# A change to a kernel

A Trainium2 kernel in raw Bass. Each change is traced through the code before it is run; then its result is given, and at the end why.

## The inputs

From the reference program:

~~~python
D_MODEL = 1024
BATCH = 1
SEQ = 512
DEPTH = 1
GRID_W = 64
CTX_LEN = 256
N_MIX_GROUPS = 4
D_GROUP = D_MODEL // N_MIX_GROUPS
D_MIX = N_MIX_GROUPS * D_GROUP
A_HEADS = 4
A_QK = 32
A_V = D_GROUP // A_HEADS
Q_BLOCK = 128
ROPE_BASE = 10000.0
B_HEADS = 4
B_DIM = D_GROUP // B_HEADS
WIN_R = 8
WIN_C = 16
POOL_SIZES = (2, 4, 8, 16)
POOL_CH = D_GROUP // len(POOL_SIZES)
HY_CH = D_GROUP
HY_ORDER = 2
HY_SHORT = 3
HY_BANDS = 16
HY_EMB = 1 + 2 * HY_BANDS
HY_HIDDEN = 64
HY_SIN_FREQ = 1.0
HY_MIN_DECAY = math.log(1e-2) / 1.5
HY_MAX_DECAY = math.log(1e-2) / 0.3
D_IN = 2 * A_HEADS * 2 * A_QK + A_HEADS * A_V + 3 * B_HEADS * B_DIM + D_GROUP + (HY_ORDER + 1) * HY_CH
N_EXPERTS = 16
N_EXPERT_GROUPS = 4
TOPK_GROUPS = 1
TOP_K = 2
D_EXPERT = 512
EPS = 1e-6
F32 = jnp.float32
ATTN_HEADS = 8
KV_HEADS = 2
Q_PER_KV = ATTN_HEADS // KV_HEADS
HEAD_DIM = 64
D_ATTN = ATTN_HEADS * HEAD_DIM
D_KV = KV_HEADS * HEAD_DIM
WINDOW = 128
BLOCK = 128
NUM_BUCKETS = 32
D_SSM = 512
def setup_inputs(seed=0):
    out = dict(first_inputs(seed))
    for name, value in second_inputs(seed + 1).items():
        if name != "x":
            out[name + "_2"] = value
    return out
def setup_inputs(seed=0):
    import zlib
    import numpy as np
    out = dict(_drawn_inputs(seed))
    spreads = {}
    factors = {'a_lambda': 8.0,
     'b_rpb': 8.0,
     'norm_gain_2': 8.0,
     'b_gate_2': 8.0,
     'attn_sink_2': 8.0,
     'rel_bias_table_2': 3.624,
     'ssm_a_re_2': 64.0,
     'ssm_a_im_2': 47.6,
     'ssm_log_dt_2': 49.744,
     'ssm_b_re_2': 64.0,
     'ssm_b_im_2': 64.0,
     'ssm_c_re_2': 64.0,
     'ssm_c_im_2': 64.0,
     'b_glu_2': 39.57}
    for name, (base, spread) in spreads.items():
        noise = np.random.default_rng([zlib.crc32(name.encode()), seed]).standard_normal(out[name].shape)
        drawn = base * np.exp(spread * noise) if base else spread * noise
        out[name] = jnp.asarray(drawn.astype(out[name].dtype))
    for name, factor in factors.items():
        out[name] = (out[name] * factor).astype(out[name].dtype)
    return out
~~~

## The kernel

This version passes the check below. Parts that the changes do not touch are left out, as marked.

~~~python
from contextlib import ExitStack
import math
import numpy as np
import concourse.bass as bass
from concourse import mybir
F32 = mybir.dt.float32
F32R = mybir.dt.float32r
ALU = mybir.AluOpType
ACT = mybir.ActivationFunctionType
AX_X = mybir.AxisListType.X
P = 128
D = 1024
KD = D // P
T = 512
C = 256
TC = T + C
QT = T // P
# ... lines 18 to 50 left out
for _name, _n in (("ada_b", 48), ("norm1_g", 8), ("norm2_g", 8), ("final_g", 8), ("c", 8), ("c_ctx", 8),
                  ("pool_scale", 2), ("short_w", 18), ("short_b", 6), ("hy_skip", 4), ("f_b1", 1), ("f_b2", 1),
# ... lines 53 to 63 left out
SLABS = ([("ada", j) for j in range(4)] + [("w_in", j) for j in (3, 4, 0, 1, 2)] + [("ada", j) for j in range(4, 12)]
         + [("w_out", j) for j in range(2)]
# ... lines 66 to 68 left out
def turns(a, n):
    yield from [("s", 0, c) for c in range(2 if a == "a" else 1)]
    for i in range(n + 1):
# ... lines 72 to 86 left out
        if a == "b" and i >= 7 and i % HEADS == 3:
            yield ("ot", i // HEADS - 1)
def unit_of(a, turn):
# ... lines 90 to 94 left out
    if kind == "ot_a":
        return ("a", "ot"), "act"
    if kind == "s" and a == "g":
        turn = turn[0:2]
    return (a, *turn), ("dve" if kind == "o" else "act")
def units_of_block_one():
# ... lines 101 to 106 left out
    u += [(("aq",), "act"), (("ak",), "act"), (("aq_rot",), "dve"), (("ak_rot",), "dve"), (("ak_ctx",), "act")]
    u += [(("av", 0), "act"), (("av", 1), "act"), (("bq",), "act"), (("bk",), "act"), (("bk_ctx",), "act")]
    u += [(("bv", 0), "act"), (("bv", 1), "act")]
    u += [(("u_tr", 0), "act")] + [(("fwd", 0, f), "dve") for f in range(QT)]
# ... lines 111 to 120 stand in the diff
class Units:
    def __init__(self, units):
        self.at, self.released = {}, {}
        self.order = [k for k, _ in units]
# ... lines 125 to 127 left out
        for n, (key, engine) in enumerate(units):
            self.at[key] = n
            count[engine] += 1
            self.released[key] = count[engine]
# ... lines 132 to 141 left out
GQ = GP // Q_SSM
CH = 16
# ... lines 144 to 157 left out
def enumerate_rounds(n):
    i = 0
    for turn in turns("g", n):
# ... lines 161 to 164 left out
        elif turn == ("s", 1, 0):
# ... lines 166 to 172 left out
    for i, turn in enumerate_rounds(n):
# ... lines 174 to 187 left out
def two_blocks(nc, xT_d, ctxT_d, slabs_d, vec_d, row_d, small_d, tab_d, bias_b_d, moe_d, g_bias_d, ssm_B_d,
               ssm_C_d, u_scr, y_scr, token_list, stream_rows, y_rows, out_d):
    U = Units(units_of_block_one() + units_after_moe())
    slab_at = {k: n for n, k in enumerate(SLABS)}
    with ExitStack() as ctx:
# ... lines 193 to 199 left out
        def sem(name):
            return ctx.enter_context(nc.semaphore(name))
        PS = ctx.enter_context(nc.psum_tensor("PS", [P, 2 * PSLOTS, 512], F32))
        xT = sb("xT", [P, KD, T])
# ... lines 204 to 208 left out
        ones = sb("ones", [P, P])
# ... lines 210 to 221 left out
        arena = sb("arena", [P, 26640 + 1056 + 512])
        mixT = hT[:, :, 0:T]
        def region(start, shape):
            n = int(np.prod(shape))
            assert start + n <= arena.shape[1], (start, shape)
            names = "abcd"[:len(shape)]
            flat = arena[:, start:start + n]
            if len(shape) == 1:
                return flat
            return flat.rearrange(f"p ({' '.join(names)}) -> p {' '.join(names)}",
                                  **{c: s for c, s in zip(names, shape)})
        R_FWD, R_INV, R_KS, R_HY, R_QKV = 0, 4096, 8192, 12288, 12288 + 6160
        R_POOL, R_TMP = R_QKV + 8192, R_QKV + 8192 + 1056
        fwd = region(R_FWD, [2, QT, 512])
        inv = region(R_INV, [2, QT, 512])
        filt = region(R_INV, [QT, 2, 2, HY])
        spec = region(R_KS, [QT, 2, 512])
        f_b3 = region(R_HY, [2, 2, HY])
        decay = region(R_HY + 1024, [QT, HY])
        z_emb = region(R_HY + 2048, [512])
        f_w = region(R_HY + 2560, [64 + 64 + 1024])[0:HY_HID]
# ... lines 243 to 248 stand in the diff
        hy_u = region(R_HY + 6 * (T + 2), [6, T])
        rope = region(R_INV, [2, T])
        rot = region(R_INV + 1024, [P])
        raw_qk = region(R_INV + 1152, [4, T])
        rope_t = region(R_INV + 1152 + 2048, [T])
        q_a = region(R_QKV, [2, T])
        k_a = region(R_QKV + 1024, [2, TC])
        v_a = region(R_QKV + 2560, [KT, 256])
        q_b = region(R_QKV + 4096, [2, T])
        k_b = region(R_QKV + 5120, [2, TC])
        v_b = region(R_QKV + 6656, [KT, 256])
        prob = region(R_FWD, [2, 2, TC])
        probT = region(R_FWD + 3072, [TC])
        ada_row = post[0:2].rearrange("p a b -> p (a b)")
        bias_b = region(R_INV, [HEADS, BIAS_ROWS * GRID_W])
        pool_u = region(R_POOL, [2, T + 2 * POOL_PAD])
        pool_s = region(R_KS, [2, 2, T + 2 * POOL_PAD])
        pool_d = region(R_KS + 2112, [2, T])
        pool_w = region(R_KS + 3136, [2, P])
        pool_inv = region(R_HY, [2, T])
# ... lines 269 to 274 stand in the diff
        taken = region(12288, [D])
        taken_T = region(13312, [KD, P])
        moe_gT = region(14336, [DE // P, P])
        moe_g = region(14848, [DE])
        moe_s = region(15360, [DE])
# ... lines 280 to 341 left out
        def rounded(x):
            return bass.AP(twin[x.tensor.name], x.offset, x.ap)
        def as_float(x):
            return rounded(x).bitcast(F32)
        def split_weights(key):
            name, m = key
            if name == "branch":
                n = ("mg", m // 4)
                w = slab(n).rearrange("p (b k c) -> p b k c", b=2, k=4)
                return n, [w[:, c, :, P * (m % 4):P * (m % 4) + P] for c in range(2)]
            n = ("g" if name == "gate" else "out2", m // 2)
            w = slab(n).rearrange("p (k c) -> p k c", k=KD)
# ... lines 354 to 356 left out
        def V(name, lo=0, hi=None):
            a, b = VEC[name]
            return vec[:, a + lo:(b if hi is None else a + hi)]
# ... lines 360 to 363 left out
        s_act_read = sem("s_act_read")
# ... lines 365 to 390 left out
        s_sq = sem("s_sq")
# ... lines 392 to 400 left out
        s_gate = sem("s_gate")
# ... lines 402 to 410 left out
        s_pool_d = sem("s_pool_d")
        s_x1 = sem("s_x1")
# ... lines 413 to 453 left out
        s_x3 = sem("s_x3")
        s_final = sem("s_final")
        s_out = sem("s_out")
        s_uscr = sem("s_uscr")
# ... lines 458 to 463 stand in the diff
        s_m_hi, s_m_lo = sem("s_m_hi"), sem("s_m_lo")
        s_ug = sem("s_ug")
        s_bc = sem("s_bc")
        s_prep = sem("s_prep")
# ... lines 468 to 471 left out
        def bank(key, half):
            return PS[:, 2 * U.slot(key) + half, :]
        def both(key):
            s = U.slot(key)
            return PS[:, 2 * s:2 * s + 2, :].rearrange("p a b -> p (a b)")
        def banks_free(eng, key):
            was = U.before(key)
            if was is not None:
                eng.wait_ge(s_act_read if U.by[was] == "act" else s_dve_read, U.released[was])
        def read(eng, key):
            eng.wait_ge(s_act_read if U.by[key] == "act" else s_dve_read, U.released[key])
        def filled(eng, key):
            eng.wait_ge(s_filled, U.full(key))
        def slab(key):
            n = slab_at[key]
            return ring[:, n % RING, :]
        def slab_here(eng, key):
            n = slab_at[key]
            eng.wait_ge(s_slab[n % RING], 16 * (n // RING + 1))
        last_unit = {**{("ada", j): ("ada", j) for j in range(12)}, ("w_in", 3): ("hy", 0), ("w_in", 4): ("hy", 2), ("w_in", 0): ("ak_ctx",),
                     ("w_in", 1): ("bq",), ("w_in", 2): ("bv", 1), ("w_out", 0): ("wo", 1), ("w_out", 1): ("wo", 3),
# ... lines 493 to 498 left out
        def _(sp):
# ... lines 500 to 513 left out
            sp.dma_start(arena[:, R_HY:R_HY + 1024], row_d[:, ROW["f_b3"][0]:]).then_inc(s_decay_in, 16)
# ... lines 515 to 519 left out
            sp.dma_start(xT[:], xT_d).then_inc(s_x, 16)
# ... lines 521 to 541 left out
            sp.dma_start(pool_w, small_d["pool_w"]).then_inc(s_pool_in, 16)
# ... lines 543 to 573 left out
            for h in range(GQA_HEADS):
# ... lines 575 to 579 left out
                if h % 2:
# ... lines 581 to 584 left out
                    for s in range(STEP):
                        rows = slice(CH * s, CH * s + CH)
# ... lines 587 to 605 left out
        def _(pool):
            nc.gpsimd.memset(ones[:], 1.0).then_inc(s_const, 1)
# ... lines 608 to 624 left out
            for level, half in enumerate((1, 1, 2, 4)):
# ... lines 626 to 636 left out
                rows = slice(64 * half_of, 64 * half_of + 64)
                nc.gpsimd.tensor_tensor(pool_d[rows, group, :], dst[rows, group, POOL_PAD:POOL_PAD + T],
                                        pool_inv[rows, group, :], ALU.mult).then_inc(s_pool, 1)
                n += 1
                pool.wait_ge(s_pool, n)
                nc.gpsimd.tensor_tensor(pool_d[rows, group, :], pool_d[rows, group, :],
                                        pool_u[rows, group, POOL_PAD:POOL_PAD + T], ALU.subtract).then_inc(s_pool_d, 1)
                pool.wait_ge(s_pool_d, level + 1)
# ... lines 645 to 686 left out
            for q in range(Q_SSM):
                pairs = slice(GQ * q, GQ * q + GQ)
# ... lines 689 to 710 left out
                for d in range(2):
# ... lines 712 to 733 left out
                    times(out[1], out[1], tmp, ALU.subtract)
                pool.sem_inc(s_prep, 1)
        @block.scalar
        def _(act):
# ... lines 738 to 743 left out
            nc.scalar.activation(silu_c[:, :, 0], V("c"), ACT.Silu).then_inc(s_silu, 1)
            nc.scalar.activation(silu_c[:, :, 1], V("c_ctx"), ACT.Silu).then_inc(s_silu, 1)
            def ada_copy(j):
# ... lines 747 to 749 left out
                nc.scalar.activation(ada_row, bank(("ada", j), 0)[0:2, :], ACT.Copy).then_inc(s_act_read, 1)
# ... lines 751 to 759 left out
            for t in range(QT):
# ... lines 761 to 763 left out
                nc.scalar.activation(filt[:, t], filt[:, t], ACT.Square).then_inc(s_filt_sq, 1)
            def spectrum(f):
                filled(act, ("spec", f))
                nc.scalar.activation(spec[:, f].rearrange("p a b -> p (a b)"), both(("spec", f)),
                                     ACT.Copy).then_inc(s_act_read, 1)
# ... lines 769 to 771 left out
            for k in range(KD):
                if k % 4 == 0:
                    spectrum(k // 4)
                nc.scalar.activation(sq[:, k, 0:T], xT[:, k], ACT.Square).then_inc(s_sq, 1)
                nc.scalar.activation(sq[:, k, T:TC], hT[:, k, T:TC], ACT.Square).then_inc(s_sq, 1)
# ... lines 777 to 786 left out
            def copy_unit(key, dst, src, scale=1.0):
                filled(act, key)
                nc.scalar.activation(dst, src, ACT.Copy, scale=scale).then_inc(s_act_read, 1)
            def two(key, n=512):
                s = U.slot(key)
# ... lines 792 to 799 left out
            for c in range(6):
                nc.scalar.activation(hy_u[:, c], hy_raw[:, c, 1:T + 1], ACT.Identity, bias=V("short_b", c, c + 1),
                                     scale=V("short_w", 6 + c, 7 + c)).then_inc(s_conv0, 1)
# ... lines 803 to 813 left out
            nc.scalar.activation(lam[:, 2:4], lam[:, 0:2], ACT.Exp).then_inc(s_lam_e, 1)
            def out_tr(a, qt):
                key = (a, "ot", qt)
                filled(act, key)
                first = 0 if a == "a" else 2
# ... lines 819 to 830 stand in the diff
                        act.wait_ge(s_max, j + 1)
                        if i >= 2:
                            filled(act, (a, "t", i - 2))
                        elif a == "b":
                            filled(act, ("a", "t", n - 2 + i))
                        nc.scalar.activation(prob[:, i % 2, c], both(key)[:, 0:TC], ACT.Exp,
                                             bias=stat[:, j % 8, 0:1], scale=A_SCALE if a == "a" else 1.0,
                                             accum_out=stat[:, j % 8, 1:2]).then_inc(s_act_read, 1)
                    elif turn[0] == "t":
# ... lines 840 to 842 left out
                        elif a == "b":
                            filled(act, ("a", "o", n - 1))
                        nc.scalar.activation(probT, both(key)[:, 0:TC], ACT.Copy).then_inc(s_act_read, 1)
                    elif turn[0] == "ada":
                        ada_copy(i)
                    elif turn[0] == "ot_a":
                        filled(act, key)
                        nc.scalar.activation(mixT[:, 0:2], both(key).rearrange("p (a b) -> p a b", a=2),
                                             ACT.Copy).then_inc(s_act_read, 1)
                    elif turn[0] == "ot":
                        out_tr(a, i)
                if a == "a":
# ... lines 855 to 868 stand in the diff
                nc.scalar.activation(hT[:, k, 0:T], hT[:, k, 0:T], ACT.Identity,
                                     bias=mod[:, 24 + k, 0:1]).then_inc(s_h, 1)
            read(act, ("router",))
            nc.scalar.activation(rt_score, rt_score, ACT.Exp).then_inc(s_exp_r, 1)
            for t in range(QT):
# ... lines 874 to 879 left out
            nc.scalar.activation(taken_flat, PS[:, 2:4, :].rearrange("p a b -> p (a b)"), ACT.Copy).then_inc(s_taken_T, 1)
            with act.Fori(0, tiles) as j:
# ... lines 882 to 884 left out
                nc.scalar.activation(taken_flat, PS[:, 2:4, :].rearrange("p a b -> p (a b)"),
                                     ACT.Copy).then_inc(s_taken_T, 1)
                act.wait_ge(s_moe_y, j + 1)
                act.wait_ge(s_rows, 16 * j + 16)
                nc.scalar.activation(y_tile[:, 0:512], PS[:, 6, :], ACT.Copy).then_inc(s_y_act, 1)
# ... lines 890 to 892 left out
            for j, key in enumerate((("n3",), ("n4",))):
                for k in range(KD):
                    act.wait_ge(s_x2, KD * j + k + 1)
                    nc.scalar.activation(sq[:, k, 0:T], xT[:, k], ACT.Square).then_inc(s_sq, 1)
                root(5 + j, rstd[:, 0:T])
            read(act, ("n4",))
            nc.scalar.activation(ssm_p[:, 9], V("log_dt"), ACT.Exp).then_inc(s_ssm_e, 1)
            act.wait_ge(s_ssm_a, 1)
            nc.scalar.activation(ssm_p[:, 9], ssm_p[:, 0], ACT.Exp).then_inc(s_ssm_e, 1)
            nc.scalar.activation(ssm_p[:, 10], ssm_p[:, 0], ACT.Exp, scale=float(STEP)).then_inc(s_ssm_e, 1)
# ... lines 903 to 909 left out
            nc.scalar.activation(k_g[:, 0], bank(key, 0), ACT.Copy)
            nc.scalar.activation(k_g[0:64, 1], bank(key, 0)[64:128], ACT.Copy)
            nc.scalar.activation(k_g[64:128, 1], bank(key, 0)[0:64], ACT.Copy)
            nc.scalar.activation(v_g.rearrange("p a b -> p (a b)"), bank(key, 1), ACT.Copy).then_inc(s_act_read, 1)
            for j in range(2):
                copy_unit(("u", j), u_T[:, 2 * j:2 * j + 2], two(("u", j)))
            for name, z in (("za", z_a), ("zs", z_s)):
                for j in range(2):
                    filled(act, (name, j))
                    nc.scalar.activation(z[:, 2 * j:2 * j + 2], two((name, j)), ACT.Silu).then_inc(s_act_read, 1)
            n = GQA_HEADS * QT
            def ssm_step(kind, q, j=None):
# ... lines 922 to 924 left out
                elif kind == "kern":
                    filled(act, key)
                    for g2 in range(2):
                        ins = nc.scalar.activation(
                            ssm_K[0:CH].rearrange("p (a b) c -> p a b c", b=2)[:, 2 * j:2 * j + 2, g2],
                            bank(key, g2)[0:CH, 0:2 * LAGS * CH].rearrange("p (a c) -> p a c", a=2), ACT.Copy)
                    ins.then_inc(s_act_read, 1)
                elif kind == "sv":
# ... lines 933 to 935 left out
                    for r in range(2):
                        src = bank(key, r).rearrange("p (a k) -> p a k", k=NCH)
                        nc.scalar.activation(ssm_V[:, r, 0:GQ], src[:, 0:GQ], ACT.Copy)
                        ins = nc.scalar.activation(ssm_V[:, r, GQ:, ::-1], src[:, GQ:], ACT.Copy)
                    ins.then_inc(s_act_read, 1)
                else:
                    filled(act, key)
                    for g2 in range(2):
                        for a_ in range(2):
                            dst = hT[:, 2 * q + a_, T:TC].rearrange("p (b g k) -> p b g k", b=2, g=2)[:, :, g2]
                            src = bank(key, g2)[:, 2 * NCH * a_:2 * NCH * a_ + 2 * NCH].rearrange("p (b k) -> p b k", b=2)
                            ins = nc.scalar.activation(dst, src, ACT.Copy)
                    ins.then_inc(s_act_read, 1)
            for round_, turn in enumerate_rounds(n):
# ... lines 950 to 956 left out
                if turn[0] == "s":
# ... lines 958 to 963 left out
                    nc.scalar.activation(g_prob[:, i % 2, 0:cols], bank(key, 0)[:, 0:cols], ACT.Exp,
                                         bias=stat[:, i % 8, 0:1], accum_out=stat[:, i % 8, 1:2]).then_inc(s_act_read, 1)
                elif turn[0] == "t":
# ... lines 967 to 969 left out
                    nc.scalar.activation(g_probT.rearrange("p a b -> p (a b)")[:, 0:cols], bank(key, 0)[:, 0:cols],
                                         ACT.Copy).then_inc(s_act_read, 1)
            def gate(m):
# ... lines 973 to 979 left out
                ins.then_inc(s_act_read, 1)
            def high(n):
                key, whole = split_weights(SPLIT[n])
                slab_here(act, key)
                for c, w in enumerate(whole):
# ... lines 985 to 989 left out
                    nc.scalar.activation(rounded(w_hi[:, c, 0:w.shape[1]]), w, ACT.Copy).then_inc(s_w_hi, 1)
            filled(act, ("sy", Q_SSM - 1))
            for k in range(KD):
                nc.scalar.activation(rounded(h_hi[:, k]), hT[:, k, 0:T], ACT.Copy).then_inc(s_h_hi, 1)
            high(0)
            high(1)
            for c in range(3):
                nc.scalar.activation(rounded(z_hi[c]), z_a[:, c], ACT.Copy).then_inc(s_z_hi, 1)
# ... lines 998 to 1003 left out
            for j in range(2):
# ... lines 1005 to 1009 left out
                ins.then_inc(s_act_read, 1)
            for c in range(4):
                act.wait_ge(s_ssm_out, c + 1)
                if c == 0:
                    nc.scalar.activation(rounded(z_hi[3]), z_a[:, 3], ACT.Copy).then_inc(s_z_hi, 1)
                nc.scalar.activation(rounded(u_hi[:, c]), u_T[:, c], ACT.Copy).then_inc(s_u_hi, 1)
            def merged_high(m):
                act.wait_ge(s_merged, m + 1)
                nc.scalar.activation(rounded(merged_hi[:, m]), merged[:, m], ACT.Copy).then_inc(s_m_hi, 1)
# ... lines 1019 to 1028 left out
            for k in range(KD):
                act.wait_ge(s_x3, k + 1)
                nc.scalar.activation(sq2[:, k], xT[:, k], ACT.Square).then_inc(s_sq, 1)
            root(7, rstd[:, 0:T])
        @block.vector
        def _(dve):
# ... lines 1035 to 1077 left out
            for t in range(QT):
# ... lines 1079 to 1081 left out
                nc.vector.tensor_tensor(even_odd[:, 1, t], filt[:, t, :, 0], filt[:, t, :, 1],
                                        ALU.subtract).then_inc(s_eo, 1)
# ... lines 1084 to 1139 left out
            def spectrum(o):
                for f in range(QT):
# ... lines 1142 to 1153 left out
                    then(nc.vector.tensor_tensor(hy_Y[:, f, 0], hy_Y[:, f, 0], hy_B[:, 1], ALU.subtract))
                    nc.vector.tensor_tensor(hy_Y[:, f, 1], hy_Y[:, f, 1], hy_B[:, 0], ALU.add).then_inc(s_spec, 1)
            def gated(o):
# ... lines 1157 to 1159 left out
                for c in range(2):
                    u = hy_u[:, 4 + c]
                    then(nc.vector.tensor_scalar(u, u, V("hy_skip", 2 * o + c, 2 * o + c + 1), None, ALU.mult))
# ... lines 1163 to 1170 left out
                    dst = u if o == 0 else mixT[:, 6 + c]
                    nc.vector.tensor_tensor(dst, hy_u[:, 2 * o + c], u, ALU.mult).then_inc(s_gate, 1)
# ... lines 1173 to 1175 left out
            then(nc.vector.tensor_tensor(lam[:, 4:5], lam[:, 3:4], lam[:, 2:3], ALU.subtract))
# ... lines 1177 to 1200 left out
            def output(a, i):
# ... lines 1202 to 1206 left out
                else:
                    dst = post[:, qt % 2, VD * h:VD * h + VD]
                    if h == 0 and qt >= 2:
                        filled(dve, (a, "ot", qt - 2))
# ... lines 1211 to 1221 left out
                nc.vector.tensor_scalar(o_root[:], o_root[:], 1.0 / VD, EPS, ALU.mult, ALU.add).then_inc(s_mean, 1)
            def norm_a():
                inverse(3, o_root[:])
                then(nc.vector.tensor_scalar(o_root[:], o_root[:], 1.0 - LAM_INIT, None, ALU.mult))
# ... lines 1226 to 1231 stand in the diff
                if i + 1 < n:
                    row_max("a", i + 1, 0, 2 * i + 2)
                if i < n:
                    combine(i)
# ... lines 1236 to 1241 left out
            then(nc.vector.scalar_tensor_tensor(out=gain2[:], in0=mod[:, 32:40, 0], scalar=1.0,
                                                in1=V("norm2_g"), op0=ALU.add, op1=ALU.mult))
            mean_a()
            row_max("b", 0, 0, 2 * n)
            for i in range(n + 1):
                if i + 1 < n:
                    row_max("b", i + 1, 0, 2 * n + i + 1)
                if i >= 1:
# ... lines 1250 to 1255 stand in the diff
                for c in range(2):
                    m = 2 * j + c
                    ins = nc.vector.scalar_tensor_tensor(out=xT[:, m], in0=bank(key, c), scalar=mod[:, 16 + m, 0:1],
                                                         in1=xT[:, m], op0=ALU.mult, op1=ALU.add)
# ... lines 1260 to 1267 left out
            for k in range(KD):
                nc.vector.scalar_tensor_tensor(out=hT[:, k, 0:T], in0=xT[:, k], scalar=gain2[:, k:k + 1],
# ... lines 1270 to 1276 left out
            nc.vector.tensor_tensor(rt_score, by_tile, rt_a[:, 0:QT, None].broadcast_to([P, QT, EXPERTS]),
                                    ALU.subtract).then_inc(s_dve_read, 1)
# ... lines 1279 to 1327 left out
            then(nc.vector.tensor_tensor_scan(rk_incl, ones[:, 0:EXPERTS], rk_n, 0.0, ALU.mult, ALU.add))
            then(nc.vector.tensor_tensor(rk_first, rk_incl, rk_n, ALU.subtract))
# ... lines 1330 to 1498 left out
            def g_out(i):
                key = ("g", "o", i)
                h, nb = i // QT, i % QT
                rows = slice(64 * (h % 2), 64 * (h % 2) + 64)
# ... lines 1503 to 1506 left out
                nc.vector.tensor_tensor(dst, bank(key, 0)[rows, 0:P], dst, ALU.mult).then_inc(s_dve_read, 1)
# ... lines 1508 to 1581 left out
            def low(n):
                _, whole = split_weights(SPLIT[n])
                for c, w in enumerate(whole):
                    dve.wait_ge(s_w_hi, 2 * n + c + 1)
                    nc.vector.tensor_tensor(rounded(w), w, as_float(w_hi[:, c, 0:w.shape[1]]), ALU.subtract).then_inc(s_w_lo, 1)
            for k in range(KD):
                dve.wait_ge(s_h_hi, k + 1)
                nc.vector.tensor_tensor(rounded(hT[:, k, 0:T]), hT[:, k, 0:T], as_float(h_hi[:, k]), ALU.subtract).then_inc(s_h_lo, 1)
            low(0)
            low(1)
            def z_low(c):
                dve.wait_ge(s_z_hi, c + 1)
                nc.vector.tensor_tensor(rounded(z_a[:, c]), z_a[:, c], as_float(z_hi[c]), ALU.subtract).then_inc(s_z_lo, 1)
# ... lines 1595 to 1613 left out
            for c in range(4):
                dve.wait_ge(s_u_hi, c + 1)
                nc.vector.tensor_tensor(rounded(u_T[:, c]), u_T[:, c], as_float(u_hi[:, c]), ALU.subtract).then_inc(s_u_lo, 1)
            def merged_low(m):
                dve.wait_ge(s_m_hi, m + 1)
                nc.vector.tensor_tensor(rounded(merged[:, m]), merged[:, m], as_float(merged_hi[:, m]), ALU.subtract).then_inc(s_m_lo, 1)
# ... lines 1620 to 1653 left out
        def _(pe):
            def start_unit(key):
                assert key == U.order[units_done[0]], (key, U.order[units_done[0]])
                units_done[0] += 1
                banks_free(pe, key)
            units_done = [0]
            def products(out, pairs, last=False):
                for n, (lhsT, rhs) in enumerate(pairs):
                    ins = nc.tensor.matmul(out, lhsT, rhs, start=(n == 0), stop=(n == len(pairs) - 1))
                if last:
                    ins.then_inc(s_filled, 1)
                return ins
# ... lines 1666 to 1692 left out
            for t in range(QT):
                key = ("f3", t)
                start_unit(key)
                for o in range(2):
                    products(bank(key, o), [(f_small[:, 1, P * t:P * t + P], f_w[:, 128 + 512 * o:640 + 512 * o])],
                             last=(o == 1))
# ... lines 1699 to 1706 left out
            def spectra(f):
                key = ("spec", f)
                start_unit(key)
                for cs in range(2):
                    products(bank(key, cs), [(fwd[:, cs, t, P * f:P * f + P],
                                              even_odd[:, cs, t].rearrange("p a b -> p (a b)")) for t in range(QT)],
                             last=(cs == 1))
# ... lines 1714 to 1719 left out
            for j in range(4):
                o, c = j // 2, j % 2
                products(bank(key, 0)[:, 2 * j:2 * j + 2],
                         [(filt[:, t, o, d, P * c:P * c + P], ones[:, 0:2]) for t in range(QT) for d in range(2)],
                         last=(j == 3))
            key = ("n1",)
            start_unit(key)
            for k in range(KD):
                pe.wait_ge(s_sq, 2 * k + 2)
# ... lines 1729 to 1733 left out
            def chunk(w, col, ctx_cols, out, last, first_time=False):
# ... lines 1735 to 1748 left out
            def tokens(name, w, col):
                for j in range(2):
# ... lines 1751 to 1753 left out
                    for t in tiles:
                        products(both(key)[:, 256 * (t % 4):256 * (t % 4) + 256],
                                 [(hT[:, k, P * t:P * t + P], w[:, k, col:col + 256]) for k in range(KD)],
                                 last=(t == tiles[-1]))
            def w_in(j):
                slab_here(pe, ("w_in", j))
                return slab(("w_in", j)).rearrange("p (k c) -> p k c", k=KD)
# ... lines 1761 to 1769 left out
            for name, at in (("aq", 0), ("ak", 2)):
# ... lines 1771 to 1775 left out
                for c in range(2):
                    products(bank(key, c), [(rot, raw_qk[:, at + c])], last=(c == 1))
# ... lines 1778 to 1785 left out
            def transform(o):
# ... lines 1787 to 1790 left out
                else:
                    pe.wait_ge(s_gate, 2)
# ... lines 1793 to 1797 left out
                for f in range(QT):
# ... lines 1799 to 1802 left out
                    for cs in range(2):
                        products(bank(key, 0)[:, HY * cs:HY * cs + HY],
                                 [(fwd[:, cs, t, P * f:P * f + P], hy_tm[:, t]) for t in range(QT)], last=(cs == 1))
            def inverse(o):
# ... lines 1807 to 1809 left out
                for c in range(2):
                    products(bank(key, c), [(hy_Y[:, f, cs, P * c:P * c + P], inv[:, cs, f])
                                            for cs in range(2) for f in range(QT)], last=(c == 1))
# ... lines 1813 to 1818 left out
            def scores(a, i, c):
# ... lines 1820 to 1826 left out
                rows = slice(lo, lo + (32 if a == "a" else 64))
                q, k = (q_a, k_a) if a == "a" else (q_b, k_b)
                products(bank(key, 0), [(q[rows, h // 2, P * qt:P * qt + P], k[rows, h // 2, 0:T])])
                products(bank(key, 1)[:, 0:C], [(q[rows, h // 2, P * qt:P * qt + P], k[rows, h // 2, T:TC])],
                         last=True)
            def out_tr(a, qt):
                key = (a, "ot", qt)
                start_unit(key)
                read(pe, ("b", "o", HEADS * qt + HEADS - 1))
                for c in range(2):
# ... lines 1837 to 1842 stand in the diff
                    if turn[0] == "s":
                        scores(a, turn[1], turn[2])
                    elif turn[0] == "t":
                        start_unit(key)
                        if a == "a":
# ... lines 1848 to 1853 left out
                    elif turn[0] == "o":
# ... lines 1855 to 1858 left out
                        products(bank(key, 0)[:, 0:VD],
                                 [(probT[:, P * t:P * t + P], v[:, t, VD * h:VD * h + VD]) for t in range(KT)], last=True)
                    elif turn[0] == "ada":
                        ada(i)
                    elif turn[0] == "ada_tr":
                        ada_tr(i)
                    elif turn[0] == "ot_a":
# ... lines 1866 to 1869 left out
                                ins = nc.tensor.transpose(bank(key, c)[:, P * t:P * t + P],
                                                          o_a[:, t, P * c:P * c + P], ident[:])
                        ins.then_inc(s_filled, 1)
                    else:
# ... lines 1874 to 1900 stand in the diff
            pe.wait_ge(s_router_in, 16)
            pe.wait_ge(s_h, 3 * KD)
            for t in range(QT):
                products(bank(key, 0)[:, EXPERTS * t:EXPERTS * t + EXPERTS],
                         [(hT[:, k, P * t:P * t + P], router_w[:, k]) for k in range(KD)], last=(t == QT - 1))
# ... lines 1906 to 1916 left out
            for t in range(QT):
                products(bank(key, 0)[:, EXPERTS * t:EXPERTS * t + EXPERTS],
                         [(ones[:], picked[:, b]) for b in range(t)] + [(rt_tab[:, 0:P], picked[:, t])])
            products(bank(key, 1)[:, 0:EXPERTS], [(ones[:], picked[:, t]) for t in range(QT)], last=True)
# ... lines 1921 to 1933 left out
            with pe.Fori(0, tiles) as j:
                pe.wait_ge(s_taken_T, j + 1)
                pe.wait_ge(s_moe_w[0], 16 * j + 16)
                products(PS[:, 0, :], [(taken_T[:, k], w1[:, k]) for k in range(KD)]).then_inc(s_w1x, 1)
                pe.wait_ge(s_moe_w[1], 16 * j + 16)
                products(PS[:, 1, :], [(taken_T[:, k], w3[:, k]) for k in range(KD)]).then_inc(s_w3x, 1)
# ... lines 1940 to 1947 left out
                for c in range(2):
                    ins = products(PS[:, 6 + c, :], [(moe_gT[:, k], w2[:, k, 512 * c:512 * c + 512]) for k in range(DE // P)])
# ... lines 1950 to 1960 left out
            def square_sums(key, x, first):
                start_unit(key)
                for k in range(KD):
                    pe.wait_ge(s_sq, first + k + 1)
                    ins = nc.tensor.matmul(bank(key, 0), ones[:], x[:, k, 0:T], start=(k == 0), stop=(k == KD - 1))
                ins.then_inc(s_filled, 1)
            square_sums(("n3",), sq, 3 * KD)
            square_sums(("n4",), sq, 4 * KD)
            pe.wait_ge(s_h2, KD)
            def features(key, parts):
                start_unit(key)
                for c, (w, col) in enumerate(parts):
                    products(bank(key, c), [(w[:, k, col:col + P], hT[:, k, 0:T]) for k in range(KD)],
                             last=(c == len(parts) - 1))
            def in2(j):
                slab_here(pe, ("in2", j))
                return slab(("in2", j)).rearrange("p (k c) -> p k c", k=KD)
# ... lines 1978 to 1983 left out
            products(bank(key, 0), [(w[:, k, 0:P], hT[:, k, 0:T]) for k in range(KD)])
            for t in range(QT):
                products(bank(key, 1)[:, P * t:P * t + P],
                         [(hT[:, k, P * t:P * t + P], w[:, k, P:2 * P]) for k in range(KD)], last=(t == QT - 1))
# ... lines 1988 to 2006 left out
            def ssm_kern(q, j):
# ... lines 2008 to 2012 left out
                for g2 in range(2):
                    rows = slice(64 * g2, 64 * g2 + 64)
# ... lines 2015 to 2027 left out
            def ssm_sv(q):
# ... lines 2029 to 2033 left out
                for r in range(2):
                    for dg in range(2 * GQ):
                        for g2 in range(2):
                            rows = slice(64 * g2, 64 * g2 + 64)
# ... lines 2038 to 2040 left out
            def ssm_sy(q):
# ... lines 2042 to 2046 left out
                for g2 in range(2):
                    rows = slice(64 * g2, 64 * g2 + 64)
# ... lines 2049 to 2057 left out
            def g_scores(i):
                key = ("g", "s", i)
                h, nb = i // QT, i % QT
                rows = slice(64 * (h % 2), 64 * (h % 2) + 64)
# ... lines 2062 to 2067 left out
            for round_, turn in enumerate_rounds(n):
# ... lines 2069 to 2085 left out
                else:
                    start_unit(key)
                    read(pe, ("g", "t", i))
                    rows = slice(64 * (h % 2), 64 * (h % 2) + 64)
# ... lines 2090 to 2092 left out
            def split_unit(n):
# ... lines 2094 to 2102 left out
                for c, w in enumerate(whole):
# ... lines 2104 to 2112 left out
                    pairs = []
                    for k in range(w.shape[1]):
                        w_h, w_l = rounded(w_hi[:, c, k]), rounded(w[:, k])
# ... lines 2116 to 2233 left out
    key = np.arange(GRID_W)
# ... lines 2235 to 2284 left out
~~~

## The check

Each version is built for the chip and then run in the instruction-level simulator with its race detector on. The run must end, and the outputs must be finite and agree with the reference within bounds. A version can fail by a data race, a semaphore race, a deadlock, NaN or inf, wrong values, a read of memory that it has not written, or a refusal by the build. The simulator fills memory that was never written with NaN and refuses most reads of bytes that still belong to an earlier tile.

## Change 1, to the kernel above

~~~diff
--- before.py
+++ after.py
@@ -111,10 +111,11 @@
     u += [(("inv", 0), "dve"), (("u_tr", 1), "act")] + [(("fwd", 1, f), "dve") for f in range(QT)]
     u += [(("inv", 1), "dve")]
     for a in ("a", "b"):
+        if a == "b":
+            u += [(("pm",), "act")]
         u += [unit_of(a, turn) for turn in turns(a, QT * HEADS)]
         if a == "b":
             u += [((a, "ot", QT - 1), "act")]
-    u += [(("pm",), "act")]
     u += [(("wo", j), "dve") for j in range(4)]
     u += [(("n2",), "dve"), (("router",), "dve")] + [(("h_tr", t), "act") for t in range(QT)] + [(("rank",), "dve")]
     return u
@@ -243,6 +244,7 @@
         f_small = region(R_HY + 3712, [2, T])[0:HY_HID]
         even_odd = region(R_QKV, [2, QT, 2, HY])
         sq = region(R_HY, [KD, TC])
+        sq_wo = region(R_INV, [KD, T])
         hy_raw = region(R_HY, [6, T + 2])
         hy_tm = region(R_HY, [QT, HY])
         hy_Y = region(R_HY + 1024, [QT, 2, HY])
@@ -269,6 +271,11 @@
         hy_B = region(R_TMP, [2, HY])
         o_a = region(R_HY + 1024, [QT, 256])
         o_a2 = region(R_HY + 2048, [QT, 256])
+        mix_early = region(R_HY + 3072, [6, T])
+        mix_late = region(R_FWD, [2, T])
+        mix_hi = [mix_early[:, 0], mix_early[:, 1], mix_late[:, 0], mix_late[:, 1],
+                  mix_early[:, 2], mix_early[:, 3], mix_early[:, 4], mix_early[:, 5]]
+        wo_hi = [region(R_QKV + 4096 * j, [KD, 512]) for j in range(2)]
         h_rows = region(0, [QT, D])
         moe_y = region(0, [QT, D])
         moe_hi = region(8192, [QT, D])
@@ -458,6 +465,8 @@
         s_chunk = sem("s_chunk")
         s_w_hi = sem("s_w_hi")
         s_w_lo = sem("s_w_lo")
+        s_mix_hi, s_mix_lo = sem("s_mix_hi"), sem("s_mix_lo")
+        s_wo_hi, s_wo_lo = sem("s_wo_hi"), sem("s_wo_lo")
         s_h_hi, s_h_lo = sem("s_h_hi"), sem("s_h_lo")
         s_z_hi, s_z_lo = sem("s_z_hi"), sem("s_z_lo")
         s_u_hi, s_u_lo = sem("s_u_hi"), sem("s_u_lo")
@@ -819,12 +828,38 @@
                 nc.scalar.activation(mixT[:, first:first + 2, P * qt:P * qt + P],
                                      bank(key, 0)[:, 0:2 * P].rearrange("p (a b) -> p a b", a=2),
                                      ACT.Copy).then_inc(s_act_read, 1)
+            def mix_high(c):
+                nc.scalar.activation(rounded(mix_hi[c]), mixT[:, c], ACT.Copy).then_inc(s_mix_hi, 1)
+            def wo_high(j, chunk):
+                rows = slice(2 * chunk, 2 * chunk + 2)
+                w = slab(("w_out", j)).rearrange("p (k c) -> p k c", k=KD)
+                nc.scalar.activation(rounded(wo_hi[j][:, rows]), w[:, rows], ACT.Copy).then_inc(s_wo_hi, 1)
+            def pool_mix_out():
+                key = ("pm",)
+                filled(act, key)
+                for g in range(2):
+                    ins = nc.scalar.activation(mixT[:, 4 + g], bank(key, g), ACT.Copy, scale=V("pool_scale", g, g + 1))
+                ins.then_inc(s_act_read, 1)
             n = QT * HEADS
             for a in ("a", "b"):
                 base = 0 if a == "a" else 2 * n
+                if a == "b":
+                    pool_mix_out()
                 for turn in turns(a, n):
                     key, reader = unit_of(a, turn)
                     i = turn[-1]
+                    if a == "b" and turn[0] == "t" and i == 4:
+                        act.wait_ge(s_act_read, U.released[("a", "ot")])
+                        for c in (0, 1, 4):
+                            mix_high(c)
+                    elif a == "b" and turn[0] == "t" and i == 5:
+                        act.wait_ge(s_gate, 4)
+                        for c in (5, 6, 7):
+                            mix_high(c)
+                    elif a == "b" and turn[0] == "t" and 6 <= i <= 9:
+                        if i == 6:
+                            slab_here(act, ("w_out", 0))
+                        wo_high(0, i - 6)
                     if turn[0] == "s":
                         _, i, c = turn
                         j = base + (2 * i + c if a == "a" else i)
@@ -855,14 +890,15 @@
                     root(3, o_root[:])
                 else:
                     out_tr(a, QT - 1)
-            key = ("pm",)
-            filled(act, key)
-            for g in range(2):
-                ins = nc.scalar.activation(mixT[:, 4 + g], bank(key, g), ACT.Copy, scale=V("pool_scale", g, g + 1))
-            ins.then_inc(s_act_read, 1)
+            read(act, ("b", "ot", QT - 1))
+            for c in (2, 3):
+                mix_high(c)
+            slab_here(act, ("w_out", 1))
+            for chunk in range(4):
+                wo_high(1, chunk)
             for k in range(KD):
                 act.wait_ge(s_x1, k + 1)
-                nc.scalar.activation(sq[:, k, 0:T], xT[:, k], ACT.Square).then_inc(s_sq, 1)
+                nc.scalar.activation(sq_wo[:, k], xT[:, k], ACT.Square).then_inc(s_sq, 1)
             root(4, rstd[:, 0:T])
             for k in range(KD):
                 act.wait_ge(s_hmul, 2 * KD + k + 1)
@@ -1226,6 +1262,15 @@
                 then(nc.vector.tensor_tensor(oh, oh, o_root[:, :, None].broadcast_to([P, QT * HEADS, VD]), ALU.mult))
                 nc.vector.tensor_tensor(oh, oh, R("subln")[:, None, :].broadcast_to([P, QT * HEADS, VD]),
                                         ALU.mult).then_inc(s_o, 1)
+            def mix_low(c, m):
+                dve.wait_ge(s_mix_hi, m + 1)
+                nc.vector.tensor_tensor(rounded(mixT[:, c]), mixT[:, c], as_float(mix_hi[c]), ALU.subtract).then_inc(s_mix_lo, 1)
+            def wo_low(j, chunk):
+                rows = slice(2 * chunk, 2 * chunk + 2)
+                w = slab(("w_out", j)).rearrange("p (k c) -> p k c", k=KD)
+                dve.wait_ge(s_wo_hi, 4 * j + chunk + 1)
+                nc.vector.tensor_tensor(rounded(w[:, rows]), w[:, rows], as_float(wo_hi[j][:, rows]),
+                                        ALU.subtract).then_inc(s_wo_lo, 1)
             for c in range(2):
                 row_max("a", 0, c, c)
             for i in range(n + 1):
@@ -1250,6 +1295,18 @@
                     output("b", i - 1)
                 if i == 0:
                     norm_a()
+                if i == 6:
+                    for m, c in enumerate((0, 1, 4)):
+                        mix_low(c, m)
+                elif i == 7:
+                    for m, c in enumerate((5, 6, 7)):
+                        mix_low(c, 3 + m)
+                elif 8 <= i <= 11:
+                    wo_low(0, i - 8)
+            for m, c in enumerate((2, 3)):
+                mix_low(c, 6 + m)
+            for chunk in range(4):
+                wo_low(1, chunk)
             for j in range(4):
                 key = ("wo", j)
                 filled(dve, key)
@@ -1837,6 +1894,12 @@
                     ins = nc.tensor.transpose(bank(key, 0)[:, P * c:P * c + P], post[:, qt % 2, P * c:P * c + P], ident[:])
                 ins.then_inc(s_filled, 1)
             for a in ("a", "b"):
+                if a == "b":
+                    key = ("pm",)
+                    start_unit(key)
+                    pe.wait_ge(s_pool_d, 4)
+                    for g in range(2):
+                        products(bank(key, g), [(pool_w[:, g], pool_d[:, g])], last=(g == 1))
                 for turn in turns(a, n):
                     key, _ = unit_of(a, turn)
                     i = turn[-1]
@@ -1874,27 +1937,25 @@
                         out_tr(a, i)
                 if a == "b":
                     out_tr(a, QT - 1)
-            key = ("pm",)
-            start_unit(key)
-            pe.wait_ge(s_pool_d, 4)
-            for g in range(2):
-                products(bank(key, g), [(pool_w[:, g], pool_d[:, g])], last=(g == 1))
             for j in range(4):
                 key = ("wo", j)
                 start_unit(key)
                 if j == 0:
-                    read(pe, ("pm",))
-                    pe.wait_ge(s_gate, 4)
-                slab_here(pe, ("w_out", j // 2))
+                    pe.wait_ge(s_mix_lo, KD)
                 w = slab(("w_out", j // 2)).rearrange("p (k c) -> p k c", k=KD)
                 for c in range(2):
                     col = 256 * (j % 2) + P * c
-                    products(bank(key, c), [(w[:, k, col:col + P], mixT[:, k]) for k in range(KD)], last=(c == 1))
+                    pairs = []
+                    for k in range(KD):
+                        w_h, w_l = rounded(wo_hi[j // 2][:, k, col:col + P]), rounded(w[:, k, col:col + P])
+                        pairs += [(w_h, rounded(mix_hi[k])), (w_h, rounded(mixT[:, k])), (w_l, rounded(mix_hi[k]))]
+                    pe.wait_ge(s_wo_lo, 4 * (j // 2) + 4)
+                    products(bank(key, c), pairs, last=(c == 1))
             key = ("n2",)
             start_unit(key)
             for k in range(KD):
                 pe.wait_ge(s_sq, 2 * KD + k + 1)
-                ins = nc.tensor.matmul(bank(key, 0), ones[:], sq[:, k, 0:T], start=(k == 0), stop=(k == KD - 1))
+                ins = nc.tensor.matmul(bank(key, 0), ones[:], sq_wo[:, k], start=(k == 0), stop=(k == KD - 1))
             ins.then_inc(s_filled, 1)
             key = ("router",)
             start_unit(key)
~~~

### Trace

Step 1. Hunks in order.
- Units: `("pm",)` moves from after attention b to before it.
- `sq_wo = region(R_INV, [KD, T])`: arena floats 4096..8192.
- `mix_early` is 15360..18432, `mix_late` 0..1024, and `wo_hi` 18448..22544 and 22544..26640.
- Four new semaphores: `s_mix_hi`, `s_mix_lo`, `s_wo_hi`, `s_wo_lo`.
- Scalar: pm copy before b; high parts at b "t" turns 4 to 9; the rest after the last `out_tr`; squares into `sq_wo`.
- Vector: low parts at i = 6..11, the rest after the loop.
- PE: pm before b; wo becomes three float32r products per k; the waits on pm, `s_gate` and the slab go; n2 reads `sq_wo`.

Step 2. Does the moved pm unit keep all counts aligned? The list puts pm after the a turns. PE calls `start_unit(key)` for pm at the head of a == "b", so the assert on `U.order` holds. Scalar calls `pool_mix_out()` at the same place, after `root(3, ...)`, and pm stays an "act" unit. `released` and slots are recomputed from the list. The order agrees on both engines.

Step 3. Can pm now block? PE waits `s_pool_d` at 4, and the GpSimd loop raises it once per level, four in all. GpSimd uses pool_u, pool_s and pool_inv, none of them an attention output. `root(3)` needs Vector's `mean_a()`, which stands before `row_max("b", 0, ...)` and so does not need pm. The DMA that feeds the pool is in omitted lines; no printed line makes it depend on b. pm writes `mixT[:, 4:6]`, hT columns whose projection readers on PE all precede attention. No cycle is visible.

Step 4. High/low numbering. Scalar order is 0,1,4 then 5,6,7 then 2,3. Vector uses `mix_low(c, m)` with m = 0,1,2 for 0,1,4; 3..5 for 5,6,7; 6,7 for 2,3, and waits `s_mix_hi` at m + 1. Trip (4, m=2) waits 3, which is the third copy. Trip (3, m=7) waits 8. PE waits `s_mix_lo` at KD = 8, all eight. wo_low: j=0 chunk 0 waits 1, chunk 3 waits 4; j=1 chunk 3 waits 8. PE waits 4 for j = 0,1 and 8 for j = 2,3. Each chunk covers k rows 2·chunk and the next, so four cover 8. Counts close, with one incrementing engine per semaphore.

Step 5. Are the sources of the high parts ready? Chunks 0 and 1 come from `ot_a`, with `act.wait_ge(s_act_read, U.released[("a", "ot")])`; pm's release is an earlier count, so chunks 4 and 5 are covered too. Chunks 6 and 7 come from Vector `gated(1)`: `act.wait_ge(s_gate, 4)`. Chunks 2 and 3: `read(act, ("b", "ot", QT - 1))`, the last release of the b transposes. Each producer has a wait on its completion.

Step 6. Could the `("a","ot")` wait sit before its own turn? The place of `ot_a` in `turns` is in omitted lines. `norm_a()` runs on Vector at b's i = 0, so its result is available from then on and a turn before t 4 is feasible. Not decided by printed lines.

Step 7. Slab wait at t 6. w_out 0 is slab 4+5+8 = 17, and the ring needs slab 17−RING released, an ada slab unless the ring is deep. `gain2` reads `mod[:, 32:40, 0]` before `mean_a()`, so ada up to slab 9 is done before b starts. The remaining two, ada 10 and 11, are in omitted turns; nothing printed puts them after t 6. PE dropped `slab_here`, but `s_wo_lo` follows `s_wo_hi`, which follows Scalar's `slab_here`, for both slabs. The slab's last user stays `("wo", 1)` and `("wo", 3)`, after the in-place subtraction.

Step 8. Scalar/Vector cycles. Vector at i = 6 has just taken `output("b", 5)`, which needs PE's o 5 and thus Scalar's t 5; the copies at t 4 lie before that. At i = 7, o 6 needs t 6, past t 5. At i = 8, o 7 needs t 7, past chunk 0 at t 6; at i = 11, o 10 needs t 10, past t 9. Scalar's own waits there are on itself, on `s_gate` and on a slab. No mutual wait.

Step 9. mix_early, 15360..18432, against `hy_u` at 12288 + 3084 = 15372..18444: a real overlap. Vector `gated(1)` reads `hy_u[:, 2 + c]` and `hy_u[:, 4 + c]`, while `mix_high(0)` waits only on `s_act_read`. Is that ordered? Scalar reached b's t 4 only after `act.wait_ge(s_max, j + 1)` for b's scores, incremented by Vector after all the gated work. The Trainium skill makes VectorE's queue strict FIFO, with completion increments; moreover `norm_a` depends on later Vector results. Ordered. `o_a2` ends at 14336 + 1024 = 15360, exactly where mix_early starts, and pool_inv ends at 13312.

Step 10. wo_hi[0], 18448..22544, covers q_a, k_a and v_a (18448 + 2560 + 1536 = 22544). It is written from t 6, after Scalar waited on the `ot_a` copy, whose PE transposes follow every a product. wo_hi[1] covers q_b, k_b and v_b; it is written after the last b transpose, which itself waits on `("b", "o", 15)`. It ends at 26640, where pool_u begins. mix_late, 0..1024, lies in `prob`; the last prob transposes precede that same `ot`, and Scalar waited on it. All three close.

Step 11. sq_wo, 4096..8192, lies over bias_b. Scalar writes after `s_x1`, which Vector raises after every b score. Moving the squares off R_HY is necessary, because sq would cover mix_early while wo 1..3 still read it. `s_sq` counts stay at 2·KD + k + 1. h_rows at 0..4096 comes from h_tr, after n2 and so after wo on PE. MoE weights are chosen by routing, but their regions and the router table's load are in omitted lines.

Step 12. Operand rules. mix_hi, wo_hi and both lows are written through `rounded(...)` and read by PE through `rounded(...)`, so both operands are float32r. Output stays [128, 512] fp32 in one bank, with start on the first of 24 pairs and stop on the last. Vector reads SBUF only, all at partition 0. The product is hi·hi + hi·lo + lo·hi, which drops only lo·lo: accurate enough. `twin` must hold arena, hT and ring; hT and the slabs are already passed to `rounded`. The arena's entry is in omitted lines, though `rounded(w_hi ...)` and `rounded(z_a ...)` suggest it.

Step 13. Weighing. No printed line gives a fault. The riskiest access is mix_early over hy_u, closed by `act.wait_ge(s_max, j + 1)` behind the in-order Vector queue. What remains is unseen: the turn of `ot_a`, the slab timing, and a DMA into 4096..8192 or R_QKV gated on the end of attention. A pass is expected; a deadlock or race from those would be next.

Verdict before the run: it passes the check (chance of passing: 77 in 100).

### Result

The version passed the check. It also gave the right result on a Trainium2 chip.

## Why change 1 passed

A near version failed with a data race:

~~~text
RaceCondition: Single-core race (core 0)
WRITE(arena) without proper synchronization with prior op READ(arena_r_51) which is PE instruction #1251, but this WRITE is only synchronized with PE instructions through #1248.
Prior Instruction I-5764 :  PE Matmult out=[dt.float32@PS_set+1024:[[4096, 128], [1, 512]]] in=[dt.float32r@arena_r_51_set+15360:[[28208, 128], [1, 512]], dt.float32r@ring_r_50_set+256:[[12288, 128], [1, 128]]] start_tensor_calc=False stop_tensor_calc=False tile_size=(128, 128) tile_position=(0, 0) 
[cut]
~~~

From that version to this one:

~~~diff
--- before.py
+++ after.py
@@ -245,4 +245,5 @@
         even_odd = region(R_QKV, [2, QT, 2, HY])
         sq = region(R_HY, [KD, TC])
+        sq_wo = region(R_INV, [KD, T])
         hy_raw = region(R_HY, [6, T + 2])
         hy_tm = region(R_HY, [QT, HY])
@@ -898,5 +899,5 @@
             for k in range(KD):
                 act.wait_ge(s_x1, k + 1)
-                nc.scalar.activation(sq[:, k, 0:T], xT[:, k], ACT.Square).then_inc(s_sq, 1)
+                nc.scalar.activation(sq_wo[:, k], xT[:, k], ACT.Square).then_inc(s_sq, 1)
             root(4, rstd[:, 0:T])
             for k in range(KD):
@@ -1955,5 +1956,5 @@
             for k in range(KD):
                 pe.wait_ge(s_sq, 2 * KD + k + 1)
-                ins = nc.tensor.matmul(bank(key, 0), ones[:], sq[:, k, 0:T], start=(k == 0), stop=(k == KD - 1))
+                ins = nc.tensor.matmul(bank(key, 0), ones[:], sq_wo[:, k], start=(k == 0), stop=(k == KD - 1))
             ins.then_inc(s_filled, 1)
             key = ("router",)
~~~

The easiest break is the reuse of R_HY. `mix_early = region(R_HY + 3072, [6, T])` takes arena 15360..18432, which lies inside `sq`, 12288..18432. The line that keeps it right is `sq_wo = region(R_INV, [KD, T])`, 4096..8192, which overlaps none of `mix_early`, `mix_late` or `wo_hi`.

The near version squared into `sq[:, k, 0:T]`. With rows of 768, k = 4 starts at 12288 + 3072 = 15360, which is `mix_hi[0]`. Its wait, `act.wait_ge(s_x1, k + 1)`, asks for 5. Vector gives that for m = 4, after `filled(dve, key)` on `("wo", 2)`. So `("wo", 3)` may still be reading.

The message fits. The write is ordered only through PE #1248. The reader, #1251, takes `arena_r_51_set+15360` and `ring_r_50_set+256`; column 256 means odd j, c = 0. Three past #1248 is likely the third product of `("wo", 3)`, `(w_l, rounded(mix_hi[k]))` at k = 0. The message does not name the writer, but the square is the only write that differs between the two versions, and of the squares only k = 4 covers 15360..15872.

The deciding rule comes from the message and the code: a Scalar write needs a wait that covers the last PE read. The kernel before the change could use `sq` here because its wo products read no arena bytes, only the slab and `mixT`.

The trace in hindsight. Step 11 decided it: squares left in R_HY would cover `mix_early`. Its "while wo 1..3 still read it" is false. The first overlapping square, k = 4, needs `s_x1` at 5, so wo 2 is already complete; only wo 3 can still be reading. Step 13 ranked `mix_early` over `hy_u` as riskiest, whereas the one break that the near run shows is the squares over `mix_early`.

Steps 6, 7, 11 and 12 left doubts on omitted lines: the `ot_a` turn, slab timing, the MoE and router loads, and the arena's entry in `twin`. The pass shows no deadlock or race from them in the simulator, and the message prints `arena_r_51_set`, so the arena has a twin. Step 9's order of the gated work also rests on calls that are not printed. The chip run gave the right result.

To carry over. When new operands are parked in a region that a later stage uses as scratch, compute which index of that stage first lands on them, and check that its wait covers the last matmul that reads them, not just an earlier unit.
